# A change to a kernel

A Trainium2 kernel in raw Bass. Each change is traced through the code before it is run; then its result is given, and at the end why.

## The inputs

From the reference program:

~~~python
D_MODEL = 2048
BATCH = 1
SEQ = 256
DEPTH = 1
CHUNK = 64
QUERY_BLOCK = 128
SB_HEADS = 8
SB_HEAD_DIM = 128
MLA_HEADS = 8
MLA_NOPE_DIM = 128
MLA_ROPE_DIM = 64
MLA_V_DIM = 128
MLA_Q_RANK = 768
MLA_KV_RANK = 512
N_BRANCHES = 2
D_FF = -(-8 * D_MODEL // (3 * 256)) * 256
ROPE_THETA = 10000.0
NORM_EPS = 1e-6
NEG_INF = -1e30
SB_WIDTH = SB_HEADS * SB_HEAD_DIM
MLA_QK_DIM = MLA_NOPE_DIM + MLA_ROPE_DIM
IN_WIDTHS = [SB_WIDTH, SB_WIDTH, SB_WIDTH, MLA_Q_RANK, MLA_KV_RANK, MLA_ROPE_DIM, N_BRANCHES * D_MODEL]
D_IN = int(sum(IN_WIDTHS))
IN_OFFSETS = [int(o) for o in np.cumsum(IN_WIDTHS)[:-1]]
DEPTH_2 = 2
GRID_W = 64
N_MIXERS = 2
BLOCK_Q = 128
CHUNK_2 = 128
RMS_EPS = 1e-6
LN_EPS = 1e-5
A_HEADS = 16
A_KV_HEADS = 4
A_HEAD_DIM = D_MODEL // A_HEADS
A_GROUP = A_HEADS // A_KV_HEADS
A_WIDTH = A_HEADS * A_HEAD_DIM
A_KV_WIDTH = A_KV_HEADS * A_HEAD_DIM
A_IN = 2 * A_WIDTH + 2 * A_KV_WIDTH
R_HEADS = 8
R_QK_DIM = D_MODEL // R_HEADS
R_V_DIM = 2 * R_QK_DIM
def setup_inputs(seed=0):
    out = dict(first_inputs(seed))
    for name, value in second_inputs(seed + 1).items():
        if name != "x":
            out[name + "_2"] = value
    return out
def setup_inputs(seed=0):
    import zlib
    import numpy as np
    out = dict(_drawn_inputs(seed))
    spreads = {}
    factors = {'q_norm': 2.935, 'attn_q_gain_2': 8.0, 'attn_k_gain_2': 8.0}
    for name, (base, spread) in spreads.items():
        noise = np.random.default_rng([zlib.crc32(name.encode()), seed]).standard_normal(out[name].shape)
        drawn = base * np.exp(spread * noise) if base else spread * noise
        out[name] = __import__('jax').numpy.asarray(drawn.astype(out[name].dtype))
    for name, factor in factors.items():
        out[name] = (out[name] * factor).astype(out[name].dtype)
    return out
~~~

## The kernel

This version passes the check below. Parts that the changes do not touch are left out, as marked.

~~~python
from collections import namedtuple
from contextlib import ExitStack
import numpy as np
import concourse.bass as bass
from concourse import mybir
F32, F32R, I32 = mybir.dt.float32, mybir.dt.float32r, mybir.dt.int32
ALU = mybir.AluOpType
ACT = mybir.ActivationFunctionType
AX = mybir.AxisListType
ds = bass.ds
P = 128
T = 2
TOK = T * P
D = 2048
DK = D // P
# ... lines 16 to 27 left out
R = 4
UE = 1024
CW = 512
UNITS = {}
# ... lines 32 to 35 left out
    UNITS[_name] = _n
    _n += _u
N_UNITS = _n
TILES = {"ffn": 0, "a": 8, "r": 16}
BANKED = {"out": 0, "down": 7, "aout": 14, "rout": 21}
DVE_STAGE = {name: i + 1 for i, name in enumerate(('r1', 'ang', 'krot_done', 'rlat', 'mla_end', 'r2', 'attn_end', 'ret_end'))}
# ... lines 42 to 45 left out
def repeat(eng, n, body, own=None, last=False):
# ... lines 47 to 63 left out
class Own:
    def __init__(self, eng, sem):
        self.eng, self.sem = eng, sem
        self.base, self.k, self.i, self.per = 0, 0, 0, 0
    def mark(self, instruction):
        instruction.then_inc(self.sem, 1)
        self.k += 1
    def now(self):
        assert not self.per
        return self.base + self.k
# ... lines 74 to 87 left out
        self.base, self.k, self.i, self.per = self.base + n * self.per, 0, 0, 0
Apart = namedtuple("Apart", "hi lo raw landed landings order room")
# ... lines 90 to 96 stand in the diff
        top = [lo_end]
        size = nc.sbuf_usable_end - lo_end
        def place(name, shape, dt, offset):
            n = 4
            for s in shape[1:]:
                n *= s
            assert offset + n <= lo_end + size, (name, offset + n - lo_end, size)
            return nc.alloc_sbuf_tensor_at(name, shape, dt, offset=offset)
        def put(name, shape, dt):
            t = place(name, shape, dt, top[0])
            n = 4
            for s in shape[1:]:
                n *= s
            top[0] += -(-n // 32) * 32
            return t
# ... lines 112 to 114 left out
        xh = put("xh", [P, DK, TOK], F32R)
        xl = put("xl", [P, DK, TOK], F32R)
        s0 = put("s0", [P, T, CW], F32)
        s1 = put("s1", [P, T, CW], F32)
        ident = put("ident", [P, P], F32)
        ident_r = put("ident_r", [P, P], F32R)
        ntri = put("ntri", [P, P], F32R)
        nones = put("nones", [P, P], F32R)
        mask_sb = put("mask_sb", [P, 3 * P], F32R)
        mask_mla = put("mask_mla", [P, T * TOK], F32R)
# ... lines 125 to 130 stand in the diff
        rlat = put("rlat", [P, 4], F32)
        r2 = put("r2", [P, 2], F32)
        ssum = put("ssum", [P, 16], F32)
        rs_v = put("rs_v", [P, 16], F32)
        rs_y = put("rs_y", [P, 16], F32)
        rs_t = put("rs_t", [P, 16], F32)
        warm = put("warm", [P, 2], F32)
        mark = put("mark", [P, 1], F32)
# ... lines 139 to 144 left out
        mv = put("mv", [P, 2, 2], F32)
        lg = put("lg", [P, 16], F32)
        h0 = -(-top[0] // 512) * 512
        h = place("h", [P, T, D], F32, h0)
        K = 1024
# ... lines 150 to 209 left out
        apl = place("apl", [P, T, TOK], F32R, h0 + 82 * K)
        obuf = place("obuf", [P, 2, 4, TOK], F32, h0 + 95 * K)
# ... lines 212 to 218 stand in the diff
        ptl = place("ptl", [P, 2, T, TOK], F32R, h0 + 36 * K)
        rvh = place("rvh", [P, 2, T, R_V], F32R, h0 + 40 * K)
# ... lines 221 to 229 left out
        lng2 = place("lng2", [P, 2, D], F32, h0 + 32 * K)
        acc = ctx.enter_context(nc.psum_tensor("acc", [P, 2, T, CW], F32))
        aux = ctx.enter_context(nc.psum_tensor("aux", [P, 4, CW], F32))
        banks = [acc[:, 0, 0], acc[:, 0, 1], acc[:, 1, 0], acc[:, 1, 1], aux[:, 0], aux[:, 1], aux[:, 2], aux[:, 3]]
        whole = [acc[:].rearrange("p a b c -> p (a b c)"), aux[:].rearrange("p a c -> p (a c)")]
        names = {}
        def sem(name):
            if name not in names:
                names[name] = ctx.enter_context(nc.semaphore(name))
            return names[name]
        landed = [sem(f"weights_landed{s}") for s in range(R)]
        hi_done, lo_done, used = sem("hi_done"), sem("lo_done"), sem("unit_used")
        apart_hi, apart_lo = sem("apart_hi"), sem("apart_lo")
        apart = {}
        def set_apart(first, places):
            for j, (at_kb, room) in enumerate(places):
                both = place(f"apart{first + j}", [P, 2, UE], F32R, h0 + at_kb * K)
                whole_ = place(f"apart_raw{first + j}", [P, UE], F32, h0 + at_kb * K + 4 * UE)
                apart[first + j] = Apart(both[:, 0], both[:, 1], whole_[:], sem(f"apart_landed{j}"), 16 * (len(apart) // R + 1),
                                         len(apart), room)
        set_apart(UNITS["up"] - 2 * R, ((48, None), (56, None), (64, None), (72, None)))
        set_apart(UNITS["up"], ((102, None), (16, None), (24, ("out_stage", 8)), (32, ("out_stage", 16))))
        set_apart(UNITS["aqkv"] - 2 * R, ((84, None), (92, None), (100, None), (16, ("down_stage", 8))))
        set_apart(UNITS["aqkv"], ((24, ("down_stage", 16)), (32, ("down_stage", 24)), (40, ("down_stage", 32)),
# ... lines 254 to 260 stand in the diff
            return base % R, base // R + i * (per // R) - skipped // R, n - skipped, n
        def is_apart(n):
            return isinstance(n, int) and n in apart
        def used_first(n):
            return n - 2 * R + 1 if is_apart(n - R) else n - R + 1
        consts, act_own, dve_own = sem("consts"), sem("act_own"), sem("dve_own")
# ... lines 267 to 270 left out
        def _(sp):
# ... lines 272 to 330 left out
            def ret(i):
                cols = [i * CW, i * CW + 2048, i * 1024 + 4096, i * 1024 + 4608, i * 1024 + 8192, i * 1024 + 8704]
# ... lines 333 to 336 left out
            for n in range(4 * T):
                t, cols = n // 4, slice(n % 4 * CW, (n % 4 + 1) * CW)
                sp.wait_ge(sem("result"), n + 1)
                sp.dma_start(out[t * P:(t + 1) * P, cols], h[:, t, cols]).then_inc(sem("stored"), 16)
            sp.wait_ge(sem("stored"), 16 * 4 * T)
        @block.gpsimd
        def _(pool):
# ... lines 344 to 350 stand in the diff
                            (mask_raw[:, 2 * P:5 * P], c_mask_sb), (mask_raw[:, 5 * P:9 * P], c_mask_mla)])
            pool.wait_ge(sem("dve_stage"), DVE_STAGE["mla_end"])
            pool.dma_start(h[:], x.rearrange("(t p) n -> p t n", p=P)).then_inc(sem("x_again"), 16)
            bring("gains_in", [(gbc1[:], g_post_mix.partition_broadcast(P))])
            pool.wait_ge(sem("mixer_done"), 8)
            bring("gains_in", [(gbc2[:], g_post_ffn.partition_broadcast(P))])
            pool.wait_ge(sem("ffn_done"), 8)
# ... lines 358 to 365 stand in the diff
                              (dist[:, 0], c_dist_f.rearrange("(t p) n -> p t n", p=P)),
# ... lines 367 to 373 stand in the diff
                pe.matmul(dst, lh, rh, start=start, stop=False, skip_group_check=True)
                pe.matmul(dst, lh, rl, start=False, stop=False, skip_group_check=True)
                return pe.matmul(dst, ll, rh, start=False, stop=stop, skip_group_check=True)
            def unit(base, i, per, pair, kt0, restart=None, sh=xh, sl=xl, width=CW):
                slot, turn, r, n = unit_of(base, i, per)
                pe.wait_ge(lo_done, r + 1)
                for k in range(2):
                    for t in range(T):
                        tok = slice(t * P, (t + 1) * P)
# ... lines 383 to 385 left out
                last.then_inc(used, 1)
# ... lines 387 to 392 left out
            def turn_block(t, b, done, name):
                pe.wait_ge(sem(done), 4 * t + b + 1)
                for j in range(4):
                    last = pe.transpose(banks[4 * t + b][:, j * P:(j + 1) * P],
                                        h[:, t, (4 * b + j) * P:(4 * b + j + 1) * P], ident[:])
                last.then_inc(sem("tile_tr"), 1)
            def turn_after(bank, blocks, done, name):
                for b in blocks.get(bank, ()):
                    turn_block(0, b, done, name)
            def rows(name, n_kt, sh, sl, free, turned, copied, meanwhile=None):
                def by_tile():
                    for t in range(T):
                        tok = slice(t * P, (t + 1) * P)
                        for half in range(2):
# ... lines 407 to 410 left out
                            for c in range(2):
                                cols = slice(c * CW, (c + 1) * CW)
# ... lines 413 to 425 left out
                def body(i):
                    for k in range(4):
                        pe.wait_ge(sem(name + "_stage"), i * 4 + k + 3)
                        for half in range(2):
                            slot, turn, r, n = unit_of(UNITS[name] + 4 + 2 * k + half, i, 8)
                            pe.wait_ge(lo_done, r + 1)
                            for c in range(2):
                                for t in range(T):
                                    tok = slice(t * P, (t + 1) * P)
                                    cols = slice(c * CW, (c + 1) * CW)
# ... lines 436 to 439 left out
                def half_body():
                    for k in range(2):
                        kt = n_kt - 6 + k
                        pe.wait_ge(sem(name + "_stage"), kt + 1)
                        for half in range(2):
                            slot, turn, r, n = unit_of(UNITS[name] + 2 * kt + half, 0, 4)
                            pe.wait_ge(lo_done, r + 1)
                            for c in range(2):
                                for t in range(T):
                                    tok = slice(t * P, (t + 1) * P)
                                    cols = slice(c * CW, (c + 1) * CW)
# ... lines 451 to 453 left out
                def deep():
                    for t in range(T):
                        tok = slice(t * P, (t + 1) * P)
                        for half in range(2):
                            for c in range(2):
                                cols = slice(c * CW, (c + 1) * CW)
                                for kt in range(n_kt - 4, n_kt):
                                    slot, turn, r, n = unit_of(UNITS[name] + 2 * kt + half, 0, 4)
                                    hi, lo = (apart[n].hi, apart[n].lo) if is_apart(n) else (whi[:, slot], wlo[:, slot])
                                    if t == 0 and c == 0:
                                        pe.wait_ge(sem(name + "_stage"), kt + 1)
# ... lines 465 to 470 left out
                                if (t, half, c) == (1, 1, 1):
                                    last.then_inc(used, 2 * R)
# ... lines 473 to 488 left out
            def first_unit():
                for k in range(2):
                    pe.wait_ge(sem("x_split"), k + 1)
                    pe.wait_ge(lo_done if k else first_lo, 1)
                    for t in range(T):
                        tok = slice(t * P, (t + 1) * P)
                        last = three(acc[:, 1, t], xh[:, k, tok], xl[:, k, tok], whi[:, 0, k * CW:(k + 1) * CW],
                                     wlo[:, 0, k * CW:(k + 1) * CW], start=k == 0, stop=False)
                last.then_inc(used, 1)
            def qkv(i):
                for c in range(2):
                    at_least(pe, sem("qkv_evA"), i * 2 + c - 1)
# ... lines 501 to 507 stand in the diff
                        if first and c == 0 and u == 0:
# ... lines 509 to 545 left out
                        pe.wait_ge(sem("dve_stage"), DVE_STAGE["krot_done"])
# ... lines 547 to 581 left out
            for c in range(4):
# ... lines 583 to 588 left out
                for u in range(2):
                    slot, turn, r, n = unit_of(UNITS["ukv"] + 2 * c + u, 0, 4)
                    pe.wait_ge(lo_done, r + 1)
                    for k in range(2):
                        for t in range(T):
                            tok = slice(t * P, (t + 1) * P)
# ... lines 595 to 651 left out
            def mla_logits(n, hh):
# ... lines 653 to 656 left out
                for t in range(T):
                    tok, keys = slice(t * P, (t + 1) * P), slice(0, (t + 1) * P)
                    cols = slice(t * TOK, t * TOK + (t + 1) * P)
# ... lines 660 to 713 left out
            def mix_copied():
                pe.wait_ge(sem("mix_cpA"), 4)
# ... lines 716 to 726 stand in the diff
                    for u in range(4):
                        n = UNITS[phase] + u
# ... lines 729 to 736 stand in the diff
                                         start=u == 0 and k == 0, stop=False)
                        if t == 1:
                            last.then_inc(used, 1)
# ... lines 740 to 745 left out
            def up(i):
                first = isinstance(i, int) and i == 0
                at_least(pe, sem("up_act"), i)
                for u in range(4 if first else 0, 16):
                    if first and u in (4, 6):
                        pe.wait_ge(sem("tile_lo"), TILES["ffn"] + u // 2 + 5)
# ... lines 752 to 764 left out
            def a_turn(c):
# ... lines 766 to 768 left out
                turn_blocks(s1, 4).then_inc(sem("a_ctr"), 1)
# ... lines 770 to 774 left out
                        pe.wait_ge(sem("tile_lo"), TILES["a"] + u // 2 + 5)
# ... lines 776 to 778 left out
            def ag_logits(n, e, kv):
                pe.wait_ge(sem("ag_q"), n + 1)
                at_least(pe, sem("ag_exp"), n - 1)
                for t in range(T):
                    tok = slice(t * P, (t + 1) * P)
# ... lines 784 to 843 left out
            def ag_turned():
                pe.wait_ge(sem("ag_pl"), 16)
# ... lines 846 to 853 stand in the diff
                turn_blocks(s1, 4).then_inc(sem("r_ctr"), 1)
            def r_scores(n, hh):
                pe.wait_ge(sem("r_qlo"), n)
                for jt in range(T):
                    keys = slice(jt * P, (jt + 1) * P)
# ... lines 859 to 863 left out
            def r_out(i, hh):
                pe.wait_ge(sem("r_pl"), i * 2 + hh + 1)
                pe.wait_ge(sem("r_evD"), i * 6 + hh + 3)
                for t in range(T):
                    tok = slice(t * P, (t + 1) * P)
# ... lines 869 to 875 left out
            def ret(i):
                first = isinstance(i, int) and i == 0
                for c in range(6):
# ... lines 879 to 886 stand in the diff
                        if c == 1 and u == 4:
# ... lines 888 to 915 left out
        def _(act):
            own = Own(act, act_own)
            A = nc.scalar.activation
            def split(base, i, per):
                slot, turn, r, n = unit_of(base + R, i, per)
                if isinstance(n, int) and n >= N_UNITS:
                    return
                if is_apart(n):
                    act.wait_ge(apart[n].landed, apart[n].landings)
                    A(apart[n].hi, apart[n].raw, ACT.Copy).then_inc(apart_hi, 1)
                    return
                act.wait_ge(landed[slot], 16 * (turn + 1))
                at_least(act, used, used_first(n))
                A(whi[:, slot], raw[:, slot], ACT.Copy).then_inc(hi_done, 1)
            def stage(name, src, sh, kt0, i=0):
                kt = i * 4 + kt0
# ... lines 932 to 963 left out
            def x_hi(k):
                if k in pieces:
                    act.wait_ge(sem(f"x_in{pieces.index(k)}"), 16)
                A(xh[:, k], xT_raw[:, k], ACT.Copy, scale=gpre_c[:, k:k + 1]).then_inc(sem("x_hi"), 1)
# ... lines 968 to 972 left out
            for u in range(1, R):
                x_hi(2 * u)
                x_hi(2 * u + 1)
                split(u - R, 0, R)
            def x_squares():
# ... lines 978 to 984 stand in the diff
                A(dst, acc[:, pair, 0] if src is None else src, ACT.Copy, scale=scale).then_inc(sem(name), 1)
# ... lines 986 to 990 left out
            def bring_tokens(n):
                t, cols = n // 4, slice(n % 4 * CW, (n % 4 + 1) * CW)
                act.dma_start(x_tok[:, t, cols], x[t * P:(t + 1) * P, cols]).then_inc(sem("x_tok_in"), 16)
            def qkv(i):
                for c in range(2):
                    for u in range(8):
# ... lines 997 to 1007 left out
                        if c == 1 and u == 3 and first:
                            act.wait_ge(sem("dve_stage"), DVE_STAGE["r1"])
# ... lines 1010 to 1020 left out
            act.wait_ge(sem("dve_stage"), DVE_STAGE["ang"])
# ... lines 1022 to 1030 left out
            def lat_hi(blocks):
                for b in blocks:
                    act.wait_ge(sem("lat_tr"), b // 2 + 1)
                    A(latTh[:, b], aux[:, b // 2 % 4, (b % 2) * TOK:(b % 2 + 1) * TOK], ACT.Copy,
                      scale=glat_c[:, b:b + 1]).then_inc(sem("lat_hi"), 1)
# ... lines 1036 to 1055 left out
            act.wait_ge(sem("dve_stage"), DVE_STAGE["rlat"])
# ... lines 1057 to 1199 left out
            def bank_ready(name, end, b):
                if b < 7:
                    act.wait_ge(sem("bank_done"), BANKED[name] + b + 1)
                else:
                    act.wait_ge(used, end)
            def squares(name, end, b):
                bank_ready(name, end, b)
                if b >= 4:
                    act.wait_ge(sem("ss_banks"), BANKED[name] // 7 * 8 + b - 3)
                A((s0, s1)[b % 4 // 2][:, b % 2], banks[b], ACT.Square,
                  accum_out=ssum[:, b:b + 1]).then_inc(sem("ss_banks"), 1)
            def hi_of_tile(name, t, b, gain=None):
                act.wait_ge(sem("tile_tr"), TILES[name] + 4 * t + b + 1)
                src, dst = banks[4 * t + b], xh[:, 4 * b:4 * b + 4, t * P:(t + 1) * P]
                if gain is None:
                    last = A(dst, src.rearrange("p (k n) -> p k n", k=4), ACT.Copy)
                else:
# ... lines 1217 to 1236 stand in the diff
            def h_squares():
                for t in range(T):
# ... lines 1239 to 1243 left out
            def up_cp(j, bank=0):
                act.wait_ge(sem("up_tr"), j + 1)
                A(flat(actT[:, ds(j * 4, 2)]), aux[:, bank], ACT.Copy).then_inc(sem("up_cpA"), 1)
            def up(i):
                for u in range(16):
# ... lines 1249 to 1255 left out
                    if u == 7:
                        if isinstance(i, int) and i == 0:
                            act.wait_ge(sem("dve_stage"), DVE_STAGE["r2"])
                        act.wait_ge(used, i * 16 + UNITS["up"] + 8)
# ... lines 1260 to 1269 left out
            def a_ev(c, pair, done):
                act.wait_ge(used, done)
# ... lines 1272 to 1309 left out
            def ag_exp(n, e):
                act.wait_ge(sem("ag_max"), n + 1)
                at_least(act, sem("ag_ptr"), n - 1)
                for t in range(T):
                    last = A(ap_[:, e % 2, t], aux[:, e % 2, t * TOK:(t + 1) * TOK], ACT.Exp,
                             bias=nmax[:, e, t:t + 1], accum_out=psum_[:, e, t:t + 1])
# ... lines 1316 to 1320 left out
            def ag_silu(g, pair):
                act.wait_ge(used, g * 8 + UNITS["ag"] + 8)
                at_least(act, sem("ag_ctr"), g)
                A(s0[:], acc[:, pair], ACT.Silu).then_inc(sem("ag_silu"), 1)
            def ag(i):
                for c in range(2):
# ... lines 1327 to 1338 left out
                    for u in range(8):
# ... lines 1340 to 1351 left out
                        if c == 1 and u in (1, 3, 5, 6) and isinstance(i, int) and i == 1:
                            act.wait_ge(sem("ag_cpD"), 1)
                            stage("aout", agT, osh3, (1, 3, 5, 6).index(u))
                        if c == 1 and u == 6 and isinstance(i, int) and i == 1:
                            A(warm[:, 1:2], warm[:, 0:1], ACT.Silu)
            repeat(act, 2, ag, last=True)
            ag_silu(3, 1)
# ... lines 1359 to 1365 stand in the diff
                A(lg[:], lg[:], ACT.Ln, scale=-1.0, bias=1.0).then_inc(sem("act_stage"), 1)
            def r_ev(i, c):
                act.wait_ge(used, i * 48 + 8 * (c + 1) + UNITS["ret"])
                if c == 0:
                    A(s0[:, 0], acc[:, 0, 0], ACT.Copy).then_inc(sem("r_evA"), 1)
                elif c == 1:
                    at_least(act, sem("r_rot"), i * 2 + 1)
                    A(s0[:, 0], acc[:, 1, 0], ACT.Copy, scale=R_QK ** -0.5).then_inc(sem("r_evA"), 1)
# ... lines 1374 to 1391 left out
            def r_gcp(n, bank=0):
                act.wait_ge(sem("r_gtr"), n + 1)
                A(flat(rgT[:, ds(n * 4, 2)]), aux[:, bank], ACT.Copy).then_inc(sem("r_gcpA"), 1)
            def ret(i):
# ... lines 1396 to 1425 left out
        def _(dve):
            own = Own(dve, dve_own)
            V = nc.vector
            def f32(x_):
                return x_.bitcast(F32)
# ... lines 1431 to 1434 left out
            def split(base, i, per):
                slot, turn, r, n = unit_of(base + R, i, per)
                if isinstance(n, int) and n >= N_UNITS:
                    return
                if is_apart(n):
                    own_room = apart[n]
                    dve.wait_ge(apart_hi, own_room.order + 1)
                    V.tensor_tensor(own_room.lo, own_room.raw, f32(own_room.hi), ALU.subtract).then_inc(apart_lo, 1)
                    return
                dve.wait_ge(hi_done, r + 1)
                at_least(dve, used, used_first(n))
                V.tensor_tensor(wlo[:, slot], raw[:, slot], f32(whi[:, slot]), ALU.subtract).then_inc(lo_done, 1)
            def stage(name, src, sh, sl, kt0, i=0):
                kt = i * 4 + kt0
# ... lines 1449 to 1483 left out
            def rsqrt_one(c, meanwhile):
                v, y, t_, ti, vh = (x_[:, c:c + 1] for x_ in (rs_v, rs_y, rs_t, rs_i, rs_h))
                own.mark(V.tensor_scalar(ti, v.bitcast(I32), 1, None, ALU.logical_shift_right))
                own.step(V.tensor_scalar(vh, v, -0.5, None, ALU.mult))
                seeded = V.tensor_scalar(y.bitcast(I32), ti, -1.0, RSQRT_SEED, ALU.mult, ALU.add)
                for n in range(3):
                    own.mark(seeded if n == 0 else V.scalar_tensor_tensor(y, t_, 1.5, y, ALU.add, ALU.mult))
                    ready = own.now()
                    meanwhile(n)
                    dve.wait_ge(dve_own, ready)
                    own.step(V.scalar_tensor_tensor(t_, y, vh, y, ALU.mult, ALU.mult))
                own.mark(V.scalar_tensor_tensor(y, t_, 1.5, y, ALU.add, ALU.mult))
                meanwhile(3)
                own.wait()
# ... lines 1498 to 1505 left out
            V.tensor_tensor(wlo[:, 0, 0:CW], raw[:, 0, 0:CW], f32(whi[:, 0, 0:CW]), ALU.subtract).then_inc(first_lo, 1)
            x_lo(1)
            dve.wait_ge(hi_done, 1)
            V.tensor_tensor(wlo[:, 0, CW:UE], raw[:, 0, CW:UE], f32(whi[:, 0, CW:UE]), ALU.subtract).then_inc(lo_done, 1)
# ... lines 1510 to 1513 left out
            def first_norm():
# ... lines 1515 to 1517 left out
                V.tensor_copy(r1[:], rs_y[:, 0:2]).then_inc(sem("dve_stage"), 1)
                dve.wait_ge(sem("dve_stage"), DVE_STAGE["r1"])
            def ev(name, dst, src, scale, done):
                dve.wait_ge(used, done)
                V.tensor_scalar(dst, src, scale, None, ALU.mult).then_inc(sem(name), 1)
# ... lines 1523 to 1525 left out
            def qkv(i):
                for c in range(2):
# ... lines 1528 to 1539 left out
                        if c == 1 and u == 5 and first:
                            cp("qkv", flat(qkT[:, 2:4]), aux[:, 1], 0)
# ... lines 1542 to 1548 stand in the diff
            own.wait()
            own.step(V.tensor_scalar(kk[:], ang[:], float(1 / (2 * np.pi)), ROUND, ALU.mult, ALU.add))
            own.step(V.tensor_scalar(kk[:], kk[:], -ROUND, None, ALU.add))
            rest = 2 * np.pi
# ... lines 1553 to 1560 left out
            V.tensor_scalar(ang[:], ang[:], PI_F, -PI_F, ALU.min, ALU.max).then_inc(sem("dve_stage"), 1)
            dve.wait_ge(sem("act_stage"), ACT_STAGE["sines"])
            for half in range(2):
                cols = slice(half * 32, half * 32 + 32)
# ... lines 1565 to 1579 left out
            def k_rope():
# ... lines 1581 to 1584 left out
                V.tensor_copy(krot[:, :, ROPE:P], rtm2[:, :, 0:ROPE]).then_inc(sem("dve_stage"), 1)
# ... lines 1586 to 1593 left out
                V.tensor_copy(mark[:], rs_y[:, 0:1]).then_inc(sem("dve_stage"), 1)
# ... lines 1595 to 1737 left out
            V.tensor_copy(mark[:], rs_y[:, 0:1]).then_inc(sem("dve_stage"), 1)
# ... lines 1739 to 1741 left out
            def mix(i):
# ... lines 1743 to 1757 left out
                dve.wait_ge(used, i * 8 + UNITS["mix"] + 8)
# ... lines 1759 to 1764 left out
                V.tensor_tensor(s0[:], s0[:], s1[:], ALU.add).then_inc(sem("mix_dve"), 1)
# ... lines 1766 to 1771 left out
            def bank_ready(name, end, b):
                if b < 7:
                    dve.wait_ge(sem("bank_done"), BANKED[name] + b + 1)
                else:
                    dve.wait_ge(used, end)
            def lo_of_tile(name, t, b, gain=None):
                dve.wait_ge(sem("tile_hi"), TILES[name] + 4 * t + b + 1)
                src, tok = banks[4 * t + b], slice(t * P, (t + 1) * P)
                if gain is None:
                    last = V.tensor_tensor(xl[:, 4 * b:4 * b + 4, tok], src.rearrange("p (k n) -> p k n", k=4),
                                           f32(xh[:, 4 * b:4 * b + 4, tok]), ALU.subtract)
                else:
                    for k in range(4):
                        kt = 4 * b + k
# ... lines 1786 to 1791 stand in the diff
                def gained(t, b):
                    dve.wait_ge(sem("ss_banks"), n_before + 4 * t + b + 1)
                    if t == 1:
                        dve.wait_ge(sem(done), b + 1)
                    own.mark(V.tensor_tensor(cols(tmp, b), banks[4 * t + b], cols(gain_row, b), ALU.mult))
                def added(t):
# ... lines 1798 to 1800 left out
                    for b in range(4):
                        V.scalar_tensor_tensor(cols(h[:, t], b), cols(tmp, b), rs_y[:, t:t + 1], cols(h[:, t], b),
                                               ALU.mult, ALU.add).then_inc(sem(done), 1)
# ... lines 1804 to 1816 left out
            dve.wait_ge(sem("gains_in"), 16)
            add_normed(0, "ffn", "up", gbc1, tmp1, "mixer_done", gffn_c)
            def ffn_norm():
# ... lines 1820 to 1824 left out
                V.tensor_copy(mark[:], rs_y[:, 0:1]).then_inc(sem("dve_stage"), 1)
# ... lines 1826 to 1852 left out
            dve.wait_ge(sem("gains_in"), 32)
            add_normed(8, "a", "aqkv", gbc2, tmp2, "ffn_done")
            def gained_tables():
                dve.wait_ge(sem("tables_in"), 64)
                for w in range(2):
                    gain = gtab[:, w:w + 1]
# ... lines 1859 to 1991 left out
            def ag_turned():
# ... lines 1993 to 1995 left out
                V.tensor_copy(mark[:], rs_y[:, 0:1]).then_inc(sem("dve_stage"), 1)
                dve.wait_ge(sem("ag_cpD"), 4)
            rows("aout", DK, agT, osh3, osl3, ag_turned)
            def add_layer_norm(product, end, tab, done, name=None):
                def cols(x_, b):
                    return x_[:, b * CW:(b + 1) * CW]
                def added(t, b):
                    bank_ready(product, end, 4 * t + b)
                    own.mark(V.scalar_tensor_tensor(cols(h[:, t], b), cols(h[:, t], b), float(ALPHA), banks[4 * t + b],
                                                    ALU.mult, ALU.add))
                    return own.now()
                for t in range(T):
                    for b in range(4):
                        if t == 0 and name:
                            split(end - R + b, 0, R)
# ... lines 2011 to 2031 stand in the diff
                    at_least(dve, sem("r_gtr"), i * 2)
# ... lines 2033 to 2035 left out
                elif c < 4:
                    dve.wait_ge(sem("r_evA"), i * 6 + c + 1)
                    V.tensor_tensor(rvl[:, c - 2], acc[:, c % 2], f32(rvh[:, c - 2]), ALU.subtract).then_inc(sem("r_evD"), 1)
# ... lines 2039 to 2049 left out
            def r_decay_arg(n, hh):
                head = n
                own.step(V.tensor_scalar(dmat[:, hh], dist[:, 0], at2(lg, head), None, ALU.mult))
                V.scalar_tensor_tensor(dmat[:, hh], dist[:, 1], at2(lg, head + 8), dmat[:, hh], ALU.mult,
                                       ALU.add).then_inc(sem("r_dexp"), 1)
            def at2(t_, n):
                return t_[:, n:n + 1] if isinstance(n, int) else t_[:, ds(n, 1)]
            def r_qlo(n, which):
                for b in range(2):
                    dve.wait_ge(sem("r_qhi"), n * 2 + b + 1)
                    V.tensor_tensor(flat(rql[:, which, 2 * b:2 * b + 2]), aux[:, b],
                                    f32(flat(rqh[:, which, 2 * b:2 * b + 2])), ALU.subtract).then_inc(sem("r_qlo"), 1)
# ... lines 2062 to 2086 left out
            def ret(i):
# ... lines 2088 to 2125 left out
            repeat(dve, 4, ret, own, last=True)
            def r_turned():
                r_gcp(7, 3)
                V.tensor_copy(mark[:], rs_y[:, 0:1]).then_inc(sem("dve_stage"), 1)
# ... lines 2130 to 2135 stand in the diff
    f = np.float32
    j, q = np.arange(P)[:, None], np.arange(P)[None, :]
    mask_sb = np.zeros((P, 3 * P), f)
    mask_sb[:, 0:P] = np.where(j >= q, BIG, 0)
    mask_sb[:, 2 * P:] = np.where(j >= q, BIG, 0)
# ... lines 2141 to 2164 left out
def kernel(**inputs):
# ... lines 2166 to 2168 left out
    def columns(v):
        return v.reshape(-1, P).T
    arrays = {
        "x": a["x"][0], "xT": a["x"][0].T.reshape(DK, P, TOK).transpose(1, 0, 2), "positions": columns(a["positions"][0]),
        "g_pre": columns(a["norm_pre_mix"][0]), "w_in": a["w_in"][0], "b_gate": a["b_gate"][0],
        "g_lat": columns(np.concatenate([a["q_norm"][0], a["kv_norm"][0]])),
        "w_uq": a["w_uq"][0], "w_ukv": a["w_ukv"][0], "w_o_sb": a["w_o_sb"][0], "w_o_mla": a["w_o_mla"][0],
        "w_out": a["w_out"][0], "g_post_mix": a["norm_post_mix"][0], "g_ffn": columns(a["norm_pre_ffn"][0]),
        "w_gate_up": a["w_gate_up"][0], "w_down": a["w_down"][0], "g_post_ffn": a["norm_post_ffn"][0],
        "a_w_in": a["attn_w_in_2"][0], "a_q_gain": a["attn_q_gain_2"][0], "a_k_gain": a["attn_k_gain_2"][0],
# ... lines 2179 to 2184 stand in the diff
    nc = bacc.Bacc("TRN2", target_bir_lowering=False, num_devices=1)
    args = {k: nc.dram_tensor(k, v.shape, mybir.dt.from_np(v.dtype), kind="ExternalInput").ap() for k, v in arrays.items()}
    args["out"] = nc.dram_tensor("out", (TOK, D), F32, kind="ExternalOutput").ap()
# ... lines 2188 to 2190 left out
~~~

## The check

Each version is built for the chip and then run in the instruction-level simulator with its race detector on. The run must end, and the outputs must be finite and agree with the reference within bounds. A version can fail by a data race, a semaphore race, a deadlock, NaN or inf, wrong values, a read of memory that it has not written, or a refusal by the build. The simulator fills memory that was never written with NaN and refuses most reads of bytes that still belong to an earlier tile.

## Change 1, to the kernel above

~~~diff
--- before.py
+++ after.py
@@ -90,7 +90,7 @@
 def build(nc, x, xT, positions, g_pre, w_in, b_gate, g_lat, w_uq, w_ukv, w_o_sb, w_o_mla, w_out, g_post_mix,
           g_ffn, w_gate_up, w_down, g_post_ffn, a_w_in, a_q_gain, a_k_gain, a_w_out, r_w_in, r_decay, r_w_out,
           ln_gain, ln_bias, c_ident, c_ntri, c_nones, c_mask_sb, c_mask_mla, c_invf, c_cos_a, c_sin_a,
-          c_cos_r, c_sin_r, c_dist_f, c_dist_b, out):
+          c_cos_r, c_sin_r, c_dist_f, c_dist_b, ln_cols, out):
     gates_dram = nc.dram_tensor("gates_scratch", (TOK, 2 * D), F32, kind="Internal").ap()
     with ExitStack() as ctx:
         lo_end = -(-nc.sbuf_base // 512) * 512
@@ -125,6 +125,7 @@
         gpre_c = put("gpre_c", [P, DK], F32)
         gffn_c = put("gffn_c", [P, DK], F32)
         glat_c = put("glat_c", [P, 10], F32)
+        ln_c = put("ln_c", [P, 2 * DK], F32)
         cos_m = put("cos_m", [P, T, ROPE], F32)
         sin_m = put("sin_m", [P, T, ROPE], F32)
         r1 = put("r1", [P, 2], F32)
@@ -212,7 +213,7 @@
         sqt = place("sqt", [P, T, CW], F32, h0 + 88 * K)
         gtab = place("gtab", [P, 2, HD], F32, h0 + 92 * K)
         ctab = place("ctab", [P, 2, T, HD], F32, h0 + 93 * K)
-        lng1 = place("lng1", [P, 2, D], F32, h0 + 64 * K)
+        lng1 = place("lng1", [P, 2, D], F32, h0 + 48 * K)
         rqh = place("rqh", [P, 2, 4, TOK], F32R, h0 + 16 * K)
         rql = place("rql", [P, 2, 4, TOK], F32R, h0 + 24 * K)
         pth = place("pth", [P, 2, T, TOK], F32R, h0 + 32 * K)
@@ -254,7 +255,7 @@
                                      (48, ("down_stage", 40))))
         set_apart(UNITS["ret"] - 2 * R, ((16, None), (24, None), (32, None), (80, None)))
         set_apart(UNITS["ret"], ((88, None), (96, None), (40, ("aout_stage", 8)), (48, ("aout_stage", 16))))
-        set_apart(N_UNITS - 2 * R, ((24, None), (48, None), (56, None), (64, None)))
+        set_apart(N_UNITS - 2 * R, ((24, None), (48, ("residual", 8)), (56, ("residual", 8)), (64, None)))
         def unit_of(base, i, per):
             n = base + i * per
             skipped = sum(a < (n if isinstance(n, int) else base + per) for a in apart)
@@ -344,7 +345,7 @@
             def bring(name, pairs):
                 for dst, src in pairs:
                     pool.dma_start(dst, src).then_inc(sem(name), 16)
-            bring("consts", [(ident[:], c_ident), (gffn_c[:], g_ffn), (glat_c[:], g_lat),
+            bring("consts", [(ident[:], c_ident), (gffn_c[:], g_ffn), (glat_c[:], g_lat), (ln_c[:], ln_cols),
                              (pos_i[:], positions), (invf[:], c_invf.partition_broadcast(P))])
             pool.wait_ge(used, 4)
             bring("masks", [(mask_raw[:, 0:P], c_ntri), (mask_raw[:, P:2 * P], c_nones),
@@ -358,8 +359,6 @@
             bring("tables_in", [(gtab[:, 0], a_q_gain.partition_broadcast(P)), (gtab[:, 1], a_k_gain.partition_broadcast(P)),
                               (ctab[:, 0], c_cos_a.rearrange("(t p) n -> p t n", p=P)),
                               (ctab[:, 1], c_sin_a.rearrange("(t p) n -> p t n", p=P))])
-            pool.wait_ge(sem("dve_stage"), DVE_STAGE["attn_end"])
-            bring("gains_in", [(lng1[:, 0], ln_gain[0].partition_broadcast(P)), (lng1[:, 1], ln_bias[0].partition_broadcast(P))])
             pool.wait_ge(sem("attn_done"), 5)
             bring("tables_in", [(rcs[:, 0], c_cos_r.rearrange("(t p) n -> p t n", p=P)),
                               (rcs[:, 1], c_sin_r.rearrange("(t p) n -> p t n", p=P)),
@@ -367,7 +366,16 @@
                               (dist[:, 1], c_dist_b.rearrange("(t p) n -> p t n", p=P)),
                               (lg[:], r_decay.partition_broadcast(P))])
             pool.wait_ge(sem("dve_stage"), DVE_STAGE["ret_end"])
-            bring("gains_in", [(lng2[:, 0], ln_gain[1].partition_broadcast(P)), (lng2[:, 1], ln_bias[1].partition_broadcast(P))])
+            bring("gains_in", [(lng1[:, 0], ln_gain[0].partition_broadcast(P)), (lng1[:, 1], ln_bias[0].partition_broadcast(P))])
+            pool.wait_ge(sem("gains_in"), 64)
+            for n in range(8):
+                t, cols = n // 4, slice(n % 4 * CW, (n % 4 + 1) * CW)
+                pool.wait_ge(used, UNITS["rout"] + 8 + 4 * n)
+                nc.gpsimd.tensor_tensor(h[:, t, cols], h[:, t, cols], lng1[:, 0, cols], ALU.mult).then_inc(sem("regained"), 1)
+                pool.wait_ge(sem("regained"), n + 1)
+                nc.gpsimd.tensor_tensor(h[:, t, cols], h[:, t, cols], lng1[:, 1, cols], ALU.add).then_inc(sem("residual"), 1)
+                if n == 1:
+                    bring("gains_in", [(lng2[:, 0], ln_gain[1].partition_broadcast(P)), (lng2[:, 1], ln_bias[1].partition_broadcast(P))])
         @block.tensor
         def _(pe):
             def three(dst, lh, ll, rh, rl, start, stop):
@@ -501,7 +509,7 @@
                     at_least(pe, sem("qkv_evD"), i * 2 + c - 1)
                     first = isinstance(i, int) and i == 0
                     if first and c == 1:
-                        pe.wait_ge(consts, 16 * 5)
+                        pe.wait_ge(consts, 16 * 6)
                     for u in range(8):
                         if first and c == 0 and u:
                             pe.wait_ge(sem("x_split"), 2 * u + 2)
@@ -716,11 +724,9 @@
                 pe.wait_ge(sem("mix_cpD"), 4)
             rows("out", DK, osh1, osl1, lambda half: pe.wait_ge(sem(f"mix_free{half}"), 4), lambda: mix_turn(3, 2), mix_copied,
                  lambda bank: turn_after(bank, {1: (0, 1), 2: (2, 3)}, "mixer_done", "ffn"))
-            def first_units(name, phase, done, split_at=(1, 2, 5, 6), turn_late=()):
+            def first_units(name, phase, done, splits=1):
                 for t in range(T):
                     if t == 1:
-                        for b in turn_late:
-                            turn_block(0, b, done, name)
                         for b in range(4):
                             turn_block(1, b, done, name)
                     tok = slice(t * P, (t + 1) * P)
@@ -729,8 +735,8 @@
                         hi, lo = apart[n].hi, apart[n].lo
                         if t == 0:
                             pe.wait_ge(apart_lo, apart[n].order + 1)
-                        if u % 2 == 0:
-                            pe.wait_ge(sem("tile_lo"), TILES[name] + split_at[2 * t + u // 2])
+                        if u % 2 == 0 or splits == 2:
+                            pe.wait_ge(sem("tile_lo"), TILES[name] + splits * 4 * t + u * splits // 2 + 1)
                         for k in range(2):
                             last = three(acc[:, 0, t], xh[:, 2 * u + k, tok], xl[:, 2 * u + k, tok],
                                          hi[:, k * CW:(k + 1) * CW], lo[:, k * CW:(k + 1) * CW],
@@ -846,8 +852,8 @@
                 pe.wait_ge(sem("ag_o"), 16)
                 ag_turn(3, aux[:, 2:4])
             rows("aout", DK, osh3, osl3, ag_free, ag_turned, lambda: pe.wait_ge(sem("ag_cpD"), 4),
-                 lambda bank: turn_after(bank, {2: (0, 1)}, "attn_done", "r"))
-            first_units("r", "ret", "attn_done", (1, 2, 3, 4), (2, 3))
+                 lambda bank: turn_after(bank, {1: (0, 1), 2: (2, 3)}, "attn_done", "r"))
+            first_units("r", "ret", "attn_done", 2)
             def r_turn(n):
                 pe.wait_ge(sem("r_rot"), n + 1)
                 at_least(pe, sem("r_qlo"), 2 * n)
@@ -879,8 +885,8 @@
                     at_least(pe, sem("r_evA"), i * 6 + c - 1)
                     at_least(pe, sem("r_evD"), i * 6 + c - 1)
                     for u in range(4 if first and c == 0 else 0, 8):
-                        if first and c == 0 and u in (4, 6):
-                            pe.wait_ge(sem("tile_lo"), TILES["r"] + u + 2)
+                        if first and c == 0:
+                            pe.wait_ge(sem("tile_lo"), TILES["r"] + 8 + u + 1)
                         unit(UNITS["ret"] + 8 * c + u, i, 48, c % 2, 2 * u)
                         if c == 0 and u == 3 and not first:
                             r_gturn(i - 1, 1)
@@ -978,7 +984,7 @@
                 act.wait_ge(sem("x_tok_in"), 16 * 8)
                 for t in range(T):
                     own.step(A(whole[1], x_tok[:, t], ACT.Square, accum_out=ssum[:, t:t + 1]))
-                act.wait_ge(consts, 80)
+                act.wait_ge(consts, 16 * 6)
                 A(ident_r[:], ident[:], ACT.Copy).then_inc(sem("act_stage"), 1)
             def ev(name, c, pair, base, dst, scale, src=None):
                 act.wait_ge(used, base)
@@ -1217,20 +1223,36 @@
                     for k in range(4):
                         last = A(dst[:, k], src[:, k * P:(k + 1) * P], ACT.Copy, scale=gain[:, 4 * b + k:4 * b + k + 1])
                 last.then_inc(sem("tile_hi"), 1)
-            def between(product, name, phase, gain=None, normed=True):
+            def hi_folded(t, b):
+                act.wait_ge(sem("tile_tr"), TILES["r"] + 4 * t + b + 1)
+                if t:
+                    act.wait_ge(sem("tile_lo"), TILES["r"] + 2 * b + 2)
+                src, tok, whole_ = banks[4 * t + b], slice(t * P, (t + 1) * P), (s0, s1)[b // 2][:, b % 2]
+                ready = []
+                for k in range(4):
+                    if k == 3:
+                        act.wait_ge(act_own, ready[1])
+                        A(xh[:, 4 * b:4 * b + 2, tok], whole_[:, 0:2 * P].rearrange("p (k n) -> p k n", k=2),
+                          ACT.Copy).then_inc(sem("tile_hi"), 1)
+                    kt = 4 * b + k
+                    own.mark(A(whole_[:, k * P:(k + 1) * P], src[:, k * P:(k + 1) * P], ACT.Identity, scale=ln_c[:, kt:kt + 1],
+                               bias=ln_c[:, DK + kt:DK + kt + 1]))
+                    ready.append(own.now())
+                act.wait_ge(act_own, ready[3])
+                A(xh[:, 4 * b + 2:4 * b + 4, tok], whole_[:, 2 * P:4 * P].rearrange("p (k n) -> p k n", k=2),
+                  ACT.Copy).then_inc(sem("tile_hi"), 1)
+            def between(product, name, phase, gain=None):
                 for b in range(4):
                     split(UNITS[phase] - R + b, 0, R)
-                    if normed:
-                        squares(product, UNITS[phase], b)
+                    squares(product, UNITS[phase], b)
                 for b in range(4):
-                    if normed and b == 0:
+                    if b == 0:
                         squares(product, UNITS[phase], 4)
                         squares(product, UNITS[phase], 5)
-                    if normed and b == 2:
+                    if b == 2:
                         squares(product, UNITS[phase], 6)
                     hi_of_tile(name, 0, b, gain)
-                if normed:
-                    squares(product, UNITS[phase], 7)
+                squares(product, UNITS[phase], 7)
                 for b in range(4):
                     hi_of_tile(name, 1, b, gain)
             between("out", "ffn", "up", gffn_c)
@@ -1359,7 +1381,11 @@
             def ag_turned():
                 act.wait_ge(sem("ag_cpD"), 4)
             rows("aout", DK, agT, osh3, ag_turned)
-            between("aout", "r", "ret", normed=False)
+            for b in range(4):
+                split(UNITS["ret"] - R + b, 0, R)
+            for t in range(T):
+                for b in range(4):
+                    hi_folded(t, b)
             def log_decays():
                 act.wait_ge(sem("tables_in"), 144)
                 own.step(A(lg[:], lg[:], ACT.Exp, scale=-float(np.log(2.0))))
@@ -1542,7 +1568,7 @@
                     if c == 1 or not first:
                         ev("qkv_evD", s0[:, 1], acc[:, 1 - c, 1], r1[:, 1:2], i * 16 + 8 * (c + 1) + UNITS["qk"])
             repeat(dve, 2, qkv)
-            dve.wait_ge(consts, 80)
+            dve.wait_ge(consts, 16 * 6)
             own.step(V.tensor_copy(pos_f[:], pos_i[:]))
             for t in range(T):
                 own.mark(V.tensor_scalar(ang[:, t], invf[:], pos_f[:, t:t + 1], None, ALU.mult))
@@ -1786,6 +1812,13 @@
                         last = V.scalar_tensor_tensor(xl[:, kt, tok], src[:, k * P:(k + 1) * P], gain[:, kt:kt + 1],
                                                       f32(xh[:, kt, tok]), ALU.mult, ALU.subtract)
                 last.then_inc(sem("tile_lo"), 1)
+            def lo_folded(t, b):
+                tok, whole_ = slice(t * P, (t + 1) * P), (s0, s1)[b // 2][:, b % 2]
+                for j in range(2):
+                    kts = slice(4 * b + 2 * j, 4 * b + 2 * j + 2)
+                    dve.wait_ge(sem("tile_hi"), TILES["r"] + 2 * (4 * t + b) + j + 1)
+                    V.tensor_tensor(xl[:, kts, tok], whole_[:, 2 * j * P:(2 * j + 2) * P].rearrange("p (k n) -> p k n", k=2),
+                                    f32(xh[:, kts, tok]), ALU.subtract).then_inc(sem("tile_lo"), 1)
             def add_normed(n_before, name, phase, gain_row, tmp, done, gain=None):
                 def cols(x_, b):
                     return x_[:, b * CW:(b + 1) * CW]
@@ -2011,21 +2044,26 @@
                         ready = added(t, b)
                         dve.wait_ge(dve_own, ready)
                         own.mark(V.bn_stats(stats[:, t, b], cols(h[:, t], b)))
-                        if t == 1 and b < 2 and name:
-                            lo_of_tile(name, 0, b)
+                        if t == 1 and b >= 2 and name:
+                            lo_folded(0, b - 2)
                     own.wait()
                     own.step(V.bn_aggr(mv[:, t], stats[:, t].rearrange("p a b -> p (a b)")))
                     own.step(V.tensor_scalar(rs_v[:, t:t + 1], mv[:, t, 1:2], LN_EPS, None, ALU.add))
+                    if name:
+                        rsqrt_one(t, lambda b: None)
+                        for b in range(4):
+                            V.tensor_scalar(cols(h[:, t], b), cols(h[:, t], b), mv[:, t, 0:1], rs_y[:, t:t + 1],
+                                            ALU.subtract, ALU.mult).then_inc(sem(done), 1)
+                        continue
                     rsqrt_one(t, lambda b: own.mark(V.scalar_tensor_tensor(
                         cols(h[:, t], b), cols(h[:, t], b), mv[:, t, 0:1], cols(tab[:, 0], b), ALU.subtract, ALU.mult)))
                     for b in range(4):
                         V.scalar_tensor_tensor(cols(h[:, t], b), cols(h[:, t], b), rs_y[:, t:t + 1], cols(tab[:, 1], b),
                                                ALU.mult, ALU.add).then_inc(sem(done), 1)
                 if name:
-                    for t, b in ((1, 0), (1, 1), (0, 2), (1, 2), (0, 3), (1, 3)):
-                        lo_of_tile(name, t, b)
-            dve.wait_ge(sem("gains_in"), 64)
-            add_layer_norm("aout", UNITS["ret"], lng1, "attn_done", "r")
+                    for t, b in ((0, 2), (0, 3), (1, 0), (1, 1), (1, 2), (1, 3)):
+                        lo_folded(t, b)
+            add_layer_norm("aout", UNITS["ret"], None, "attn_done", "r")
             def r_ev(i, c):
                 dve.wait_ge(used, i * 48 + 8 * (c + 1) + UNITS["ret"])
                 if c == 0:
@@ -2130,6 +2168,7 @@
                 dve.wait_ge(sem("r_gcpA"), 8)
                 dve.wait_ge(sem("r_gcpD"), 8)
             rows("rout", 32, rgT, osh4, osl4, r_turned)
+            dve.wait_ge(sem("residual"), 8)
             dve.wait_ge(sem("gains_in"), 96)
             add_layer_norm("rout", N_UNITS, lng2, "result")
 def constants():
@@ -2179,6 +2218,7 @@
         "a_w_out": a["attn_w_out_2"][0], "r_w_in": a["ret_w_in_2"][0],
         "r_decay": a["ret_decay_exp_2"][0].reshape(-1), "r_w_out": a["ret_w_out_2"][0],
         "ln_gain": a["ln_gain_2"], "ln_bias": a["ln_bias_2"],
+        "ln_cols": columns(np.concatenate([a["ln_gain_2"][0], a["ln_bias_2"][0]])),
     }
     arrays.update(constants())
     arrays = {k: np.ascontiguousarray(v) for k, v in arrays.items()}
~~~

### Trace

1. Hunks in order.
- `build` gains `ln_cols`. `ln_c` `[P, 32]` adds 128 bytes per partition.
- `lng1` moves from h0+64K to h0+48K. The last apart places at 48 and 56 get the room `("residual", 8)`.
- `consts` grows to six DMAs, with its waits at 96.
- Pool: `lng1` loads after `ret_end`. Eight multiply/add pairs on `h` follow, with `regained` and `residual`, and `lng2` loads after n == 1.
- PE: `first_units` takes `splits`, the turn blocks move to banks 1 and 2, and `ret` waits on `tile_lo` per unit.
- ACT: `hi_folded` goes through s0/s1 with `ln_c` and two `tile_hi` increments per tile.
- DVE: `lo_folded`, a plain normalisation for "r", and a `residual` wait. The arrays gain `ln_cols`.

2. Constants. `columns` of 4096 values gives [128, 32]: columns 0-15 are gain and 16-31 are bias. `ln_c[:, DK + kt]` for kt 15 is column 31, in range. Six DMAs of 16 make 96. All three printed waits (PE, ACT, DVE) read `16 * 6`, and ACT's wait precedes `hi_folded`, so `ln_c` is written before its first read. Other waits on `consts` in left-out lines cannot be seen.

3. Space. The low region grows by 128 bytes, and `h0` rounds up to 512. The total needs `put` lines that are left out, so it cannot be formed; the growth is at most 512 bytes.

4. `gains_in`. gbc1 gives 16, gbc2 32, lng1 64, lng2 96. Pool waits 64 before reading `lng1`, and DVE waits 96 before `lng2`. The counts agree.

5. Is the Pool work on `h` ordered? n = 0 waits `used >= UNITS["rout"] + 8`, n = 3 waits +20 and n = 7 waits +36. PE's transposes of `h` lie before those units, and they waited on all eight `attn_done`. The multiply increments `regained` and the add waits n + 1, which covers the Pool read-after-write that the Trainium skill's GPSIMD page warns about. DVE waits `residual` 8 before its next use of `h`. All operands are SBUF, so Pool may take them.

6. Does `lng1` collide with apart 48 and 56? `lng1` is 2 * 2048 * 4 bytes = 16 KiB, spanning 48-64K. Each apart place is 8 KiB, because raw shares the lo half. Both have room `residual` 8, reached once Pool has made its last read. That needs `used` of N_UNITS-28 if `rout` has 64 units, well before units N_UNITS-7 and -6, so no cycle shows. Whether 48-64K is dead at `ret_end` depends on `place` lines that are left out.

7. Count `tile_hi` and `tile_lo` for "r", base 16. ACT goes t, then b, with two increments each. DVE waits `16 + 2 * (4t + b) + j + 1`. DVE's order is (0,0), (0,1), (0,2), (0,3), (1,0)...(1,3), so half j of tile (t,b) is increment 8t+2b+j+1. PE at t=0 waits 17 to 20 and at t=1 waits 25 to 28; `ret` waits 29 to 32 for u = 4 to 7. These match the k-tiles 2u and 2u+1. With `splits=1` the waits are 1, 2, 5, 6, as before.

8. Deadlock? PE turns block (0,0) after `attn_done` 1, which DVE gives after finishing t=0. DVE reaches `lo_folded(0, 0)` at t=1, b=2, after bank 6. ACT needs only `tile_tr` 17. For t=1, ACT waits `tile_lo` 16+2b+2, met by `lo_folded(0, b)`, which waits on nothing of t=1. No cycle appears.

9. s0/s1 reuse. `hi_folded(1, b)` overwrites the slice used by (0,b) only after `tile_lo` 2b+2, that is, after both DVE subtractions; these followed both ACT copies. The Identity-to-Copy dependence on ACT waits `act_own` for ready[1] and ready[3]. This is closed.

10. DVE normalisation. `rsqrt_one` ends with `own.wait()`, so rs_y is ready. `own.wait()` after the bn_stats loop precedes the in-place writes of `h`. `(h - mean) * rs` with two fp32 pointer scalars is legal. Gain and bias then reach xh/xl in ACT and the residual in Pool, so the arithmetic agrees.

11. When is PSUM bank 0 free for `first_units`? The question is whether `tile_lo` 17 still means that tile (0,0) has been fully read. Run `hi_folded(0, 0)` with src = banks[0]:
- k=0 Identity, k=1 Identity, k=2 Identity;
- at k == 3, first `act.wait_ge(act_own, ready[1])`, then the Copy of columns 0-255 into xh with `.then_inc(sem("tile_hi"), 1)`, giving 17;
- only then the k=3 Identity, reading `src[:, 3P:4P]` of bank 0;
- then the wait on ready[3] and the second Copy, giving 18.

DVE at j=0 waits `tile_hi` 17 and increments `tile_lo` to 17. PE at t=0, u=0 waits `apart_lo` and `tile_lo` 17, then issues `three(acc[:, 0, t], ...)` with `start` true. `acc[:, 0, 0]` is banks[0], all 512 columns, including columns 384-511, which the k=3 Identity reads.

12. Does another edge order that Identity before the matmul? Its completion raises `act_own`, awaited only by ACT before the second Copy, so it is published by `tile_hi` 18 and `tile_lo` 18. PE waits 18 only at u=1. `apart_lo` comes from DVE splits at t=0, whose ACT halves precede `hi_folded`. `attn_done` comes from DVE, which at t=0 waited on nothing of tile (0,0). No printed wait carries the edge. The old code signalled `tile_lo` once per tile, after all reads of the bank. In time, PE still has bank 7 of `deep` to run, so a real overlap is unlikely; the order is nevertheless luck. The PSUM page of the skill calls same-bank access by TensorE and ScalarE a collision, to be guarded per bank.

13. Neighbours. At t=1, PE writes bank 1 after `tile_lo` 25, beyond both halves of (0,1). Banks 2 and 3 come in `ret` c=1, after `tile_lo` 32. The defect is confined to bank 0 at t=0, u=0.

14. Weighing. Counts, values, rooms and the Pool chain hold on the printed lines. One fault stands: bank 0 is rewritten by PE on a half-tile signal while ACT's k=3 read of that bank is ordered by nothing. The forecast is that the race detector reports it; the doubt is that the usual timing keeps the two apart.

Verdict before the run: it fails with a data race (chance of passing: 27 in 100).

### Result

The version failed with a data race.

~~~text
PsumBankConflict: PSUM bank conflict (core 0): PE WRITE(acc) and the earlier Activation READ(acc) both use PSUM bank 0, partitions 0-31, and nothing orders them: the earlier instruction is Activation instruction #1100 and engine PE is only synchronized with Activation instructions through #1099.
Prior Instruction I-12562 : ACT Activation out=[dt.float32@s0_54_set+384:[[1024, 128], [1, 128]]] in=[dt.float32@acc_set+384:[[2048, 128], [1, 128]], dt.float32@ln_c_65_set+19:[[32, 128], [1, 1]], dt.float32@ln_c_65_set+3:[[32, 128], [1, 1]], 0] func=ActivationFunctionType.Identity  update:S[act_own]++1
Current Instruction I-8202 :  PE Matmult wait:S[tile_lo]>=17 out=[dt.float32@acc_set:[[2048, 128], [1, 512]]] in=[dt.float32r@apart596_206_set:[[2048, 128], [1, 512]], dt.float32r@xh_52_set:[[4096, 128], [1, 128]]] start_tensor_calc=True stop_tensor_calc=False tile_size=(128, 128) tile_position=(0, 0) 
~~~

## Trying a fix

Steps 11 and 12 found this. Activation instruction #1100 is the k=3 Identity reading bank 0 from column 384; the PE matmul waits only `tile_lo` 17, which covers #1099, the first Copy. The first matmul needs 18, published after `ready[3]`.

~~~diff
--- before.py
+++ after.py
@@ -737,5 +737,5 @@
                             pe.wait_ge(apart_lo, apart[n].order + 1)
                         if u % 2 == 0 or splits == 2:
-                            pe.wait_ge(sem("tile_lo"), TILES[name] + splits * 4 * t + u * splits // 2 + 1)
+                            pe.wait_ge(sem("tile_lo"), TILES[name] + max(splits, splits * 4 * t + u * splits // 2 + 1))
                         for k in range(2):
                             last = three(acc[:, 0, t], xh[:, 2 * u + k, tok], xl[:, 2 * u + k, tok],
~~~

For "r", u=0 now waits 18: the second Copy, which waited for the k=3 Identity, precedes that `tile_lo`. All other waits keep their values, and with `splits=1` nothing changes. Tile (0,0) needs no matmul of `first_units`, so no cycle arises. The remaining doubt is a hidden second fault, chiefly in `lng1` at 48K, whose earlier users rest on left-out lines. A pass is likelier than not. Chance of passing: 80 in 100.

The patched version passed the check.

The pass confirms that `tile_lo` 18 orders the bank-0 read for the check; the patched version was not run on a chip. The patch cures the fault: `max(splits, ...)` changes only the wait at t=0, u=0 for "r". It gives up starting that unit's matmuls on half a tile, and the wait at t=0, u=1 becomes redundant. Issuing the fourth Identity before the first Copy in `hi_folded` was another place to mend; that was not tried.

## Why change 1 failed

The deciding rule is that, before one engine writes a PSUM bank, its waits must cover the end of every read of that bank, in the same quadrants, by another engine. The PSUM page of the Trainium skill has TensorE and ScalarE on one bank and quadrant together raise `PSUM_COLLISION`, with wrong reads. Before the change, one `tile_lo` per tile, raised after all of its reads, protected the bank. Whether the two would overlap on a chip was not run.

The trace in hindsight. The forecast before the first run was right, and steps 11 and 12 decided it. Step 12's remark that a real overlap is "unlikely" was a guess about timing; the detector needs only the missing order. Step 5 cites the GPSIMD page too widely: its warning is about partitions that a different Q7 core wrote, while here the multiply and the add cover the same partitions, so each core reads back its own; the `regained` wait orders the pair all the same. Steps 3 and 6 left the space total and the bytes at 48-64K to unprinted `put` and `place` lines. The patched version keeps `lng1`, the `residual` rooms and the six-DMA `consts`, so its pass settles those doubts for the check.

To carry over. When a per-tile signal is split into halves, check every waiter that used it to reuse a whole PSUM bank: the first half alone must not release the bank unless another wait of the new writer covers the end of the reads that come after it.
